# A change to a kernel

A Trainium2 kernel in Tile for eight cores. Each change is traced through the code before it is run; then its result is given, and at the end why.

## The inputs

From the reference program:

~~~python
D_MODEL = 1024
BATCH = 1
SEQ = 1024
DEPTH = 1
CHUNK = 64
N_MIXERS = 3
RMS_EPS = 1e-6
POOL_WINDOWS = (2, 4, 8, 16)
POOL_GROUPS = 4
POOL_GROUP_DIM = D_MODEL // POOL_GROUPS
GDN_HEADS = 8
GDN_HEAD_DIM = D_MODEL // GDN_HEADS
GDN_CONV = 4
FOX_HEADS = 8
FOX_HEAD_DIM = D_MODEL // FOX_HEADS
FOX_BLOCK = 128
MOE_GROUPS = 4
MOE_EXPERTS_PER_GROUP = 4
MOE_EXPERTS = MOE_GROUPS * MOE_EXPERTS_PER_GROUP
MOE_TOP_K = 2
MOE_D_FF = D_MODEL // 2
kernel_name = "hybrid_pool_gdn_fox_hmoe"
~~~

The reference program's inputs, by name, type and shape, before any split over the cores:

~~~text
x: bfloat16 [1, 1024, 1024]
norm_mix_g: bfloat16 [1, 1024]
norm_ffn_g: bfloat16 [1, 1024]
pool_w_in: bfloat16 [1, 1024, 1024]
pool_w_grp: bfloat16 [1, 4, 256, 256]
pool_scale: bfloat16 [1, 1024]
gdn_w_in: bfloat16 [0, 1024, 4112]
gdn_conv_w: bfloat16 [0, 4, 3072]
gdn_a_log: bfloat16 [0, 8]
gdn_dt_bias: bfloat16 [0, 8]
gdn_norm_g: bfloat16 [0, 128]
gdn_w_out: bfloat16 [0, 1024, 1024]
fox_w_in: bfloat16 [0, 1024, 4104]
fox_b_f: bfloat16 [0, 8]
fox_q_norm_g: bfloat16 [0, 128]
fox_k_norm_g: bfloat16 [0, 128]
fox_w_out: bfloat16 [0, 1024, 1024]
moe_w_group: bfloat16 [1, 1024, 4]
moe_b_group: bfloat16 [1, 4]
moe_w_router: bfloat16 [1, 1024, 16]
moe_b_router: bfloat16 [1, 16]
moe_w_gate: bfloat16 [1, 16, 1024, 512]
moe_w_up: bfloat16 [1, 16, 1024, 512]
moe_w_down: bfloat16 [1, 16, 512, 1024]
~~~

## The kernel

This version passes the check below.

~~~python
import ml_dtypes
import numpy as np
from contextlib import ExitStack
import concourse.bass as bass
import concourse.tile as tile
from concourse import mybir
from concourse.masks import make_identity
from concourse.replica_groups import CoreAddress, get_dma_mask_from_physical, logical_to_physical_core_id
F32 = mybir.dt.float32
BF16 = mybir.dt.bfloat16
U32 = mybir.dt.uint32
I32 = mybir.dt.int32
ACT = mybir.ActivationFunctionType
ALU = mybir.AluOpType
AX = mybir.AxisListType
ENG = mybir.EngineType
CAP = 32
QCOL = ((0, 256), (256, 512), (512, 768), (768, 1024))
NQ = len(QCOL)
EPS = 1e-6
WINDOWS = (2, 4, 8, 16)
def input_shard_spec():
    ax = ("core_a", "core_b", "hbm")
    return {
        "moe_w_gate": (None, ax, None, None),
        "moe_w_up": (None, ax, None, None),
        "moe_w_down": (None, ax, None, None),
    }
BW = 128 + 16 + 16
def pool_tables():
    t = np.zeros((2, 128, 4, BW), np.float64)
    for v in range(2):
        for g, w in enumerate(WINDOWS):
            for i in range(128):
                n = min(i + 1, w) if v == 0 else w
                for r in range(max(0, i - w + 1), i + 1):
                    t[v, r, g, i] += 1.0 / n
                t[v, i, g, i] -= 1.0
            if v:
                for row in range(128):
                    for i in range(16):
                        if row % 16 - 16 > i - w:
                            t[v, row, g, 128 + i] = 1.0 / w
    b = t.astype(ml_dtypes.bfloat16)
    b[:, :, :, 144:160] = (t[:, :, :, 0:16] - b[:, :, :, 0:16].astype(np.float64)).astype(ml_dtypes.bfloat16)
    return b.reshape(2, 128, 4 * BW)
def kernel(tc, ins, outs):
    nc = tc.nc
    V, S, G, T, SP = nc.vector, nc.scalar, nc.gpsimd, nc.tensor, nc.sync
    x, out = ins["x"], outs[0]
    out2 = out[0] if len(out.shape) == 3 else out
    with ExitStack() as es:
        cst = es.enter_context(tc.sbuf_pool(name="cst", bufs=1))
        wrk = es.enter_context(tc.sbuf_pool(name="wrk", bufs=2))
        psp = es.enter_context(tc.psum_pool(name="psp", bufs=3))
        psx = es.enter_context(tc.psum_pool(name="psx", bufs=1))
        def sb(shape, dt, name):
            return cst.tile(shape, dt, name=name)
        def ps(shape, dt=F32):
            return psp.tile(shape, dt, name="ps", tag="ps")
        pas = [psx.tile([128, 2, 8, CAP], F32, name=f"pa{i}") for i in range(2)]
        pr = psx.tile([128, 20], F32, name="pr")
        pc = psx.tile([128, 1024], F32, name="pc")
        es.enter_context(tc.manual_schedule())
        xs = sb([128, 1024], BF16, "xs")
        xh = sb([16, 1024], BF16, "xh")
        win = [sb([128, 8, 256], BF16, f"win{g}") for g in range(4)]
        wgrp = sb([128, 4, 2, 256], BF16, "wgrp")
        win_v = ins["pool_w_in"][0].rearrange("(p k) c -> p k c", k=8)
        bt = sb([128, 4, BW], BF16, "bt")
        bt_d = nc.inline_tensor(pool_tables(), name="pool_tab")
        g1u = sb([128, 8], BF16, "g1u")
        row = sb([1, 1024], BF16, "row")
        vec = sb([128, 3, 8], BF16, "vec")
        wra = sb([128, 2, 8, 4], BF16, "wra")
        wrb = sb([128, 2, 8, 16], BF16, "wrb")
        bias = sb([128, 20], BF16, "bias")
        wg = [sb([128, 8, 512], BF16, f"wg{j}") for j in range(2)]
        wu = [sb([128, 8, 512], BF16, f"wu{j}") for j in range(2)]
        wd = [sb([128, 4, 1024], BF16, f"wd{j}") for j in range(2)]
        def load_win(g, k0=0, k1=8, eng=SP):
            eng.dma_start(out=win[g][:, k0:k1], in_=win_v[:, k0:k1, g * 256:(g + 1) * 256])
        def load_up(t, nm, j, eng):
            eng.dma_start(out=t[:].rearrange("p (g e) c -> p g (e c)", g=4),
                          in_=ins[nm][0, j].rearrange("(g p e) c -> p g (e c)", g=4, p=128))
        def load_dn(j, eng):
            eng.dma_start(out=wd[j][:], in_=ins["moe_w_down"][0, j].rearrange("(f p) c -> p f c", p=128))
        S.dma_start(out=g1u[:], in_=ins["norm_mix_g"][0].rearrange("(p k) -> p k", k=8))
        load_win(3, 0, 4, S)
        pid = SP.partition_id()
        SP.dma_start(out=xs[:], in_=x[0, bass.ds(pid * 128, 128), :])
        SP.dma_start(out=xh[:], in_=x[0, bass.ds(((pid + 7) % 8) * 128 + 112, 16), :])
        load_win(3, 4, 8)
        SP.dma_start(out=bt[:].rearrange("p g c -> p (g c)"), in_=bt_d[bass.ds((pid + 7) // 8, 1)].rearrange("v p c -> (v p) c"))
        load_win(2)
        SP.dma_start(out=wgrp[:], in_=ins["pool_w_grp"][0].rearrange("g (p e) c -> p g e c", e=2))
        load_win(1)
        load_win(0)
        load_up(wg[0], "moe_w_gate", 0, SP)
        load_up(wu[0], "moe_w_up", 0, SP)
        load_dn(0, SP)
        load_up(wg[1], "moe_w_gate", 1, SP)
        onesb = sb([128, 128], BF16, "onesb")
        V.memset(onesb[:], 1.0)
        wtile = sb([128, 512], BF16, "wtile")
        V.memset(wtile[:], 0.0)
        epst = sb([128, 1], F32, "epst")
        V.memset(epst[:], EPS)
        onef = sb([16, 128], F32, "onef")
        V.memset(onef[:], 1.0)
        warm = sb([128, 2], F32, "warm")
        S.activation(out=warm[:, 0:1], in_=epst[:], func=ACT.Sqrt)
        def dummy(n):
            for _ in range(n):
                pw = ps([128, 512])
                T.matmul(pw[:], lhsT=wtile[:, 0:128], rhs=wtile[:], start=True, stop=True)
        dummy(10)
        idb = sb([128, 128], BF16, "idb")
        G.affine_select(out=idb[:], in_=onesb[:], pattern=[[1, 128]], compare_op=ALU.is_equal,
                        fill=0.0, base=0, channel_multiplier=-1)
        rep = sb([16, 8, 16], F32, "rep")
        G.affine_select(out=rep[:], in_=onef[:].rearrange("p (a b) -> p a b", a=8), pattern=[[0, 8], [1, 16]],
                        compare_op=ALU.is_equal, fill=0.0, base=0, channel_multiplier=-1)
        G.dma_start(out=row[:], in_=ins["pool_scale"][:, :])
        G.dma_start(out=vec[:, 1, :].rearrange("p (g e) -> p g e", g=4), in_=ins["norm_ffn_g"][0].rearrange("(g p e) -> p g e", g=4, p=128))
        G.dma_start(out=vec[:, 2, :].rearrange("p (g e) -> p g e", g=4), in_=ins["pool_scale"][0].rearrange("(g p e) -> p g e", g=4, p=128))
        G.dma_start(out=wra[:, 1].rearrange("p (g e) c -> p g (e c)", g=4), in_=ins["moe_w_group"][0].rearrange("(g p e) c -> p g (e c)", g=4, p=128))
        G.dma_start(out=wrb[:, 1].rearrange("p (g e) c -> p g (e c)", g=4), in_=ins["moe_w_router"][0].rearrange("(g p e) c -> p g (e c)", g=4, p=128))
        G.dma_start(out=vec[:, 0, :], in_=ins["norm_ffn_g"][0].rearrange("(p k) -> p k", k=8))
        G.dma_start(out=wra[:, 0].rearrange("p k c -> p (k c)"), in_=ins["moe_w_group"][0].rearrange("(p k) c -> p (k c)", k=8))
        G.dma_start(out=wrb[:, 0].rearrange("p k c -> p (k c)"), in_=ins["moe_w_router"][0].rearrange("(p k) c -> p (k c)", k=8))
        G.dma_start(out=bias[:, 0:4], in_=ins["moe_b_group"][0:1, :].broadcast_to([128, 4]))
        G.dma_start(out=bias[:, 4:20], in_=ins["moe_b_router"][0:1, :].broadcast_to([128, 16]))
        upt = sb([128, 128], BF16, "upt")
        G.affine_select(out=upt[:], in_=onesb[:], pattern=[[1, 128]], compare_op=ALU.is_gt,
                        fill=0.0, base=0, channel_multiplier=-1)
        io16 = sb([128, 16], F32, "io16")
        G.iota(io16[:], pattern=[[1, 16]], base=0, channel_multiplier=0, allow_small_or_imprecise_dtypes=True)
        iosl = sb([128, CAP], BF16, "iosl")
        G.iota(iosl[:], pattern=[[1, CAP]], base=-128, channel_multiplier=0, allow_small_or_imprecise_dtypes=True)
        L8 = sb([128, 8], F32, "L8")
        V.memset(L8[:], -3.0e38)
        xr = [sb([128, 8, 8, CAP], BF16, f"xr{j}") for j in range(2)]
        yr0 = [sb([128, 2, 512], BF16, f"yr0{b}") for b in range(2)]
        yr1 = [sb([128, 2, c1 - c0], BF16, f"yr1{q}") for q, (c0, c1) in enumerate(QCOL)]
        og = [sb([128, 8, c1 - c0], BF16, f"og{q}") for q, (c0, c1) in enumerate(QCOL)]
        cr = sb([16, 8, 16], F32, "cr")
        V.memset(og[0][:], 0.0)
        for q in range(1, NQ):
            V.tensor_copy(og[q][:], og[0][:, :, 0:QCOL[q][1] - QCOL[q][0]])
        g1f = sb([128, 8], F32, "g1f")
        V.tensor_copy(g1f[:], g1u[:])
        pm = ps([128, 8, 128], BF16)
        ph = ps([128, 8, 16], BF16)
        for k in range(8):
            T.transpose(pm[:, k, :], xs[:, k::8], idb[:])
        for k in range(8):
            T.transpose(ph[:, k, :], xh[:, k::8], idb[0:16, 0:16])
        ss = sb([128, 2], F32, "ss")
        junk = sb([128, 1024], BF16, "junk")
        S.activation(out=junk[:], in_=xs[:], func=ACT.Square, accum_out=ss[:, 0:1])
        xg = sb([128, 8, 128], F32, "xg")
        xhi = sb([128, 8, 128], BF16, "xhi")
        xlo = sb([128, 8, 128], BF16, "xlo")
        xgh = sb([128, 8, 16], F32, "xgh")
        xhl = sb([128, 8, 32], BF16, "xhl")
        halves = (slice(0, 4), slice(4, 8))
        for kk in halves:
            V.tensor_tensor(out=xg[:, kk], in0=pm[:, kk], in1=g1f[:, kk].unsqueeze(2).broadcast_to([128, 4, 128]), op=ALU.mult)
            S.copy(xhi[:, kk], xg[:, kk])
        V.tensor_tensor(out=xgh[:], in0=ph[:], in1=g1f[:].unsqueeze(2).broadcast_to([128, 8, 16]), op=ALU.mult)
        G.tensor_copy(xhl[:, :, 0:16], xgh[:])
        G.tensor_tensor(out=xhl[:, :, 16:32], in0=xgh[:], in1=xhl[:, :, 0:16], op=ALU.subtract)
        for kk in halves:
            V.tensor_tensor(out=xlo[:, kk], in0=xg[:, kk], in1=xhi[:, kk], op=ALU.subtract)
        xT = sb([128, 8, 128], BF16, "xT")
        V.tensor_copy(xT[:], pm[:])
        S.activation(out=junk[0:16], in_=xh[:], func=ACT.Square, accum_out=ss[0:16, 1:2])
        prs = ps([128, 1])
        rs1 = sb([128, 2], F32, "rs1")
        def rstd1():
            T.matmul(prs[:], lhsT=rep[:].rearrange("p a b -> p (a b)"), rhs=ss[0:16, 1:2], start=True, stop=True)
            S.activation(out=rs1[:, 0:1], in_=ss[:, 0:1], func=ACT.Sqrt, bias=epst[:], scale=1.0 / 1024)
            S.activation(out=rs1[:, 1:2], in_=prs[:], func=ACT.Sqrt, bias=epst[:], scale=1.0 / 1024)
            V.reciprocal(out=rs1[:], in_=rs1[:])
        uh = sb([128, 4, 256], BF16, "uh")
        ul = sb([128, 4, 256], BF16, "ul")
        hh = sb([128, 4, 256], BF16, "hh")
        hl = sb([128, 4, 256], BF16, "hl")
        zh = sb([128, 4, 2, 128], BF16, "zh")
        zl = sb([128, 4, 2, 128], BF16, "zl")
        ssq = sb([128, 4], F32, "ssq")
        wgs = sb([128, 4, 2, 256], BF16, "wgs")
        pus = {g: pas[g % 2][:].rearrange("p i r c -> p i (r c)") for g in range(4)}
        def u_mm(g):
            pu = pus[g]
            for k in range(8):
                T.matmul(pu[:, 0], lhsT=xhi[:, k], rhs=win[g][:, k], start=(k == 0), stop=False)
            for k in range(8):
                T.matmul(pu[:, 0], lhsT=xlo[:, k], rhs=win[g][:, k], start=False, stop=(k == 7))
            for s in range(2):
                for j in range(4):
                    T.matmul(pu[32 * j:32 * j + 32, 1], lhsT=xhl[:, 4 * s + j], rhs=win[g][:, 4 * s + j],
                             start=(s == 0), stop=(s == 1))
        def u_ev(g):
            pu = pus[g]
            for i, (a, b) in enumerate(((uh, ul), (hh, hl))):
                S.activation(out=a[:, g], in_=pu[:, i], func=ACT.Copy, scale=rs1[:, i:i + 1])
                V.scalar_tensor_tensor(out=b[:, g], in0=pu[:, i], scalar=rs1[:, i:i + 1], in1=a[:, g],
                                       op0=ALU.mult, op1=ALU.subtract)
        def z_mm(g):
            pz = ps([128, 2, 128])
            for ct in range(2):
                T.matmul(pz[:, ct], lhsT=uh[:, g, ct::2], rhs=bt[:, g, 0:128], start=True, stop=False)
                T.matmul(pz[:, ct, 0:16], lhsT=hh[:, g, ct::2], rhs=bt[:, g, 128:144], start=False, stop=False)
                T.matmul(pz[:, ct, 0:16], lhsT=hl[:, g, ct::2], rhs=bt[:, g, 128:144], start=False, stop=False)
                if g:
                    T.matmul(pz[:, ct, 0:16], lhsT=uh[0:16, g, ct::2], rhs=bt[0:16, g, 144:160], start=False, stop=False)
                T.matmul(pz[:, ct], lhsT=ul[:, g, ct::2], rhs=bt[:, g, 0:128], start=False, stop=True)
            S.copy(zh[:, g], pz[:])
            V.tensor_tensor(out=zl[:, g], in0=pz[:], in1=zh[:, g], op=ALU.subtract)
        def y_mm(g):
            c = slice(g * 256, (g + 1) * 256)
            T.matmul(pc[:, c], lhsT=idb[:], rhs=xs[:, c], start=True, stop=False)
            for ct in range(2):
                T.matmul(pc[:, c], lhsT=zh[:, g, ct, :], rhs=wgs[:, g, ct, :], start=False, stop=(ct == 1))
            for ct in range(2):
                T.matmul(pr[:], lhsT=zh[:, g, ct, :], rhs=qh[:, g, ct, :], start=False, stop=False)
                T.matmul(pr[:], lhsT=zh[:, g, ct, :], rhs=ql[:, g, ct, :], start=False, stop=False)
                T.matmul(pr[:], lhsT=zl[:, g, ct, :], rhs=qh[:, g, ct, :], start=False, stop=(g == 0 and ct == 1))
            S.activation(out=junk[:, c], in_=pc[:, c], func=ACT.Square, accum_out=ssq[:, g:g + 1])
        vf = sb([128, 3, 8], F32, "vf")
        wf = sb([128, 2, 8, 20], F32, "wf")
        wh = sb([128, 2, 8, 20], BF16, "wh")
        wl = sb([128, 2, 8, 20], BF16, "wl")
        wgT = sb([128, 4, 2, 2, 128], BF16, "wgT")
        qh = sb([128, 4, 2, 20], BF16, "qh")
        ql = sb([128, 4, 2, 20], BF16, "ql")
        scb = sb([128, 1024], BF16, "scb")
        def scale_rows():
            for b in range(2):
                pb = ps([128, 512])
                T.matmul(pb[:], lhsT=onesb[0:1, :], rhs=row[:, b * 512:(b + 1) * 512], start=True, stop=True)
                S.copy(scb[:, b * 512:(b + 1) * 512], pb[:])
        def pool_prep():
            G.tensor_copy(vf[:], vec[:])
            G.tensor_tensor(out=vf[:, 2, :], in0=vf[:, 1, :], in1=vf[:, 2, :], op=ALU.mult)
            for i in (1, 0):
                vb = vf[:, 2 * i, :].unsqueeze(2)
                G.tensor_tensor(out=wf[:, i, :, 0:4], in0=wra[:, i], in1=vb.broadcast_to([128, 8, 4]), op=ALU.mult)
                G.tensor_tensor(out=wf[:, i, :, 4:20], in0=wrb[:, i], in1=vb.broadcast_to([128, 8, 16]), op=ALU.mult)
                G.tensor_copy(wh[:, i], wf[:, i])
                G.tensor_tensor(out=wl[:, i], in0=wf[:, i], in1=wh[:, i], op=ALU.subtract)
            for g in (3, 2, 1, 0):
                G.tensor_tensor(out=wgs[:, g], in0=wgrp[:, g],
                                in1=scb[:, g * 256:(g + 1) * 256].unsqueeze(1).broadcast_to([128, 2, 256]), op=ALU.mult)
        def q_tr(b):
            pt = ps([128, 2, 2, 2, 128], BF16)
            for i in range(2):
                for et in range(2):
                    for ct in range(2):
                        T.transpose(pt[:, i, et, ct, :], wgrp[:, 2 * b + i, ct, et::2], idb[:])
            if b:
                S.copy(wgT[:, 2 * b:2 * b + 2], pt[:])
            else:
                V.tensor_copy(wgT[:, 2 * b:2 * b + 2], pt[:])
        def q_mm():
            pq = ps([128, 4, 2, 20])
            for g in range(4):
                for ct in range(2):
                    for et in range(2):
                        for w in (wh, wl):
                            T.matmul(pq[:, g, ct, :], lhsT=wgT[:, g, et, ct, :], rhs=w[:, 1, 2 * g + et, :],
                                     start=(et == 0 and w is wh), stop=(et == 1 and w is wl))
            V.tensor_copy(qh[:], pq[:])
            V.tensor_tensor(out=ql[:], in0=pq[:], in1=qh[:], op=ALU.subtract)
        def prx():
            for k in range(8):
                T.matmul(pr[:], lhsT=xT[:, k], rhs=wh[:, 0, k, :], start=(k == 0), stop=False)
                T.matmul(pr[:], lhsT=xT[:, k], rhs=wl[:, 0, k, :], start=False, stop=False)
        scale_rows()
        pool_prep()
        u_mm(3)
        rstd1()
        u_ev(3)
        u_mm(2)
        u_ev(2)
        q_tr(1)
        q_tr(0)
        z_mm(3)
        u_mm(1)
        u_ev(1)
        q_mm()
        prx()
        z_mm(2)
        y_mm(3)
        u_mm(0)
        u_ev(0)
        z_mm(1)
        y_mm(2)
        z_mm(0)
        y_mm(1)
        y_mm(0)
        cc = es.enter_context(tc.collective(
            replica_groups=[list(range(8))],
            shared_outs=[t[:] for t in (*xr, *yr0, *yr1, *og, cr)],
            sems=5 + 2 + 2 * NQ))
        sems = cc.sems
        st = sb([128, 16], F32, "st")
        V.reduce_sum(out=st[:, 0:1], in_=ssq[:, 1:4], axis=AX.X)
        V.tensor_scalar(out=st[:, 1:2], in0=st[:, 0:1], scalar1=1.0 / 1024, scalar2=EPS, op0=ALU.mult, op1=ALU.add)
        rs2 = sb([128, 1], F32, "rs2")
        S.activation(out=rs2[:], in_=ssq[:, 0:1], func=ACT.Sqrt, bias=st[:, 1:2], scale=1.0 / 1024)
        V.reciprocal(out=rs2[:], in_=rs2[:])
        dummy(6)
        V.scalar_tensor_tensor(out=L8[:, 0:4], in0=pr[:, 0:4], scalar=rs2[:], in1=bias[:, 0:4], op0=ALU.mult, op1=ALU.add)
        L16 = sb([128, 16], F32, "L16")
        V.scalar_tensor_tensor(out=L16[:], in0=pr[:, 4:20], scalar=rs2[:], in1=bias[:, 4:20], op0=ALU.mult, op1=ALU.add)
        hn = sb([128, 1024], BF16, "hn")
        for b in range(2):
            S.activation(out=hn[:, b * 512:(b + 1) * 512], in_=pc[:, b * 512:(b + 1) * 512], func=ACT.Copy, scale=rs2[:])
        gm = sb([128, 8], F32, "gm")
        gi = sb([128, 8], U32, "gi")
        V.max(out=gm[:], in_=L8[:])
        V.max_index(out=gi[:], in_max=gm[:], in_values=L8[:])
        ne = sb([128, 4], F32, "ne")
        V.tensor_tensor(out=ne[:], in0=gi[:, 0:1].broadcast_to([128, 4]), in1=io16[:, 0:4], op=ALU.not_equal)
        el = sb([128, 16], F32, "el")
        V.scalar_tensor_tensor(out=el[:].rearrange("p (a b) -> p a b", a=4), in0=ne[:].unsqueeze(2).broadcast_to([128, 4, 4]),
                               scalar=-1.0e30, in1=L16[:].rearrange("p (a b) -> p a b", a=4), op0=ALU.mult, op1=ALU.add)
        em = sb([128, 8], F32, "em")
        ei = sb([128, 8], U32, "ei")
        V.max(out=em[:], in_=el[:])
        V.max_index(out=ei[:], in_max=em[:], in_values=el[:])
        oh = sb([128, 2, 16], F32, "oh")
        V.tensor_tensor(out=oh[:], in0=ei[:, 0:2].unsqueeze(2).broadcast_to([128, 2, 16]),
                        in1=io16[:].unsqueeze(1).broadcast_to([128, 2, 16]), op=ALU.is_equal)
        sel = sb([128, 16], BF16, "sel")
        V.tensor_tensor(out=sel[:], in0=oh[:, 0], in1=oh[:, 1], op=ALU.add)
        pp = ps([128, 32])
        T.matmul(pp[:, 0:16], lhsT=upt[:], rhs=sel[:], start=True, stop=True)
        T.matmul(pp[:, 16:32], lhsT=onesb[:], rhs=sel[:], start=True, stop=True)
        posm = sb([128, 16], BF16, "posm")
        V.scalar_tensor_tensor(out=posm[:], in0=sel[:], scalar=-128.0, in1=pp[:, 0:16], op0=ALU.mult, op1=ALU.add)
        S1 = sb([128, 2, 8, CAP], BF16, "S1")
        pv = posm[:].rearrange("p (s j) -> p j s", j=2)
        for j in range(2):
            V.tensor_tensor(out=S1[:, j], in0=pv[:, j].unsqueeze(2).broadcast_to([128, 8, CAP]),
                            in1=iosl[:].unsqueeze(1).broadcast_to([128, 8, CAP]), op=ALU.is_equal)
        cs = sb([16, 16], F32, "cs")
        S.copy(cs[:], pp[0:16, 16:32])
        cc.remote_dma_broadcast_einops(cr[:], cs[:], remote_sem=sems[4], repeat="R p e -> S p R e")
        ds_ = [sb([128, 8, 8, CAP], BF16, f"ds{j}") for j in range(2)]
        g2f = vf[:, 1, :]
        for j in range(2):
            for a in range(4):
                pd = ps([128, 2, 8, CAP])
                for e in range(2):
                    T.matmul(pd[:, e], lhsT=hn[:, a * 256 + e:(a + 1) * 256:2], rhs=S1[:, j], start=True, stop=True)
                k = 2 * a
                if a % 2 == 0:
                    V.tensor_tensor(out=ds_[j][:, :, k:k + 2, :].rearrange("p s e c -> p e s c"), in0=pd[:],
                                    in1=g2f[:, k:k + 2].unsqueeze(2).unsqueeze(3).broadcast_to([128, 2, 8, CAP]), op=ALU.mult)
                else:
                    for e in range(2):
                        S.activation(out=ds_[j][:, :, k + e, :], in_=pd[:, e], func=ACT.Copy, scale=g2f[:, k + e:k + e + 1])
                if a % 2:
                    kk = slice(2 * a - 2, 2 * a + 2)
                    cc.remote_dma_broadcast_einops(xr[j][:, :, kk, :].rearrange("p r k c -> p r (k c)"),
                                                   ds_[j][:, :, kk, :].rearrange("p s k c -> p s (k c)"),
                                                   remote_sem=sems[2 * j + a // 2], rearrange="R p S f -> S p R f")
        load_up(wu[1], "moe_w_up", 1, S)
        load_dn(1, S)
        h32 = sb([128, 1024], F32, "h32")
        for b in range(2):
            V.tensor_copy(h32[:, b * 512:(b + 1) * 512], pc[:, b * 512:(b + 1) * 512])
        cc.wait_inc(sems[4], 16, acquire=[cr[:]])
        for j in range(2):
            for a in range(2):
                cc.wait_inc(sems[2 * j + a], 16, acquire=[xr[j][:, :, 4 * a:4 * a + 4, :]])
        cm = sb([16, 16], F32, "cm")
        V.tensor_reduce(out=cm[:], in_=cr[:].rearrange("p r e -> p e r"), axis=AX.X, op=ALU.max)
        ci = sb([16, 16], I32, "ci")
        V.tensor_scalar(out=ci[:], in0=cm[:], scalar1=float(CAP), scalar2=1.0, op0=ALU.min, op1=ALU.max)
        tpid = T.partition_id()
        sin, sout = [], []
        dummy(10)
        for j in range(2):
            n = T.value_load(ci[0:1, bass.ds(tpid * 2 + j, 1)], min_val=1, max_val=CAP)
            ri, ro = T.shape_register(2 * j), T.shape_register(2 * j + 1)
            T.move_shape([ri, ro], [[(1, n), (8 * CAP, 8)], [(1, n), (CAP, 8)]])
            sin.append(ri)
            sout.append(ro)
        ex = sb([128, 32], F32, "ex")
        V.tensor_scalar(out=st[:, 2:3], in0=gm[:, 0:1], scalar1=-1.0, scalar2=None, op0=ALU.mult)
        V.tensor_scalar(out=st[:, 3:4], in0=em[:, 0:1], scalar1=-1.0, scalar2=None, op0=ALU.mult)
        S.activation(out=ex[:, 0:4], in_=L8[:, 0:4], func=ACT.Exp, bias=st[:, 2:3], accum_out=st[:, 4:5])
        S.activation(out=ex[:, 16:32], in_=el[:], func=ACT.Exp, bias=st[:, 3:4])
        S.activation(out=st[:, 5:6], in_=em[:, 1:2], func=ACT.Exp, bias=st[:, 3:4])
        S.activation(out=warm[:, 1:2], in_=st[:, 5:6], func=ACT.Silu)
        V.tensor_scalar(out=st[:, 6:7], in0=st[:, 5:6], scalar1=1.0, scalar2=st[:, 4:5], op0=ALU.add, op1=ALU.mult)
        V.reciprocal(out=st[:, 7:8], in_=st[:, 6:7])
        gt = sb([128, 16], F32, "gt")
        V.scalar_tensor_tensor(out=gt[:], in0=ex[:, 16:32], scalar=st[:, 7:8], in1=sel[:], op0=ALU.mult, op1=ALU.mult)
        Gm = sb([128, 2, 2, 8, 16], BF16, "Gm")
        gtv = gt[:].rearrange("p (s j) -> p j s", j=2)
        for j in range(2):
            for h in range(2):
                G.tensor_tensor(out=Gm[:, j, h], in0=S1[:, j, :, 16 * h:16 * h + 16],
                                in1=gtv[:, j].unsqueeze(2).broadcast_to([128, 8, 16]), op=ALU.mult)
        GT = sb([128, 4, 128], BF16, "GT")
        hh_ = [sb([128, 4, 2, 8, 16], BF16, f"hx{j}") for j in range(2)]
        def gate_up(j, f):
            fc = slice(f * 128, (f + 1) * 128)
            pa = pas[f % 2]
            for i, wt in enumerate((wg[j], wu[j])):
                for k in range(8):
                    T.matmul(pa[:, i].shape_from_register(sout[j]), lhsT=wt[:, k, fc],
                             rhs=xr[j][:, :, k, :].shape_from_register(sin[j]), start=(k == 0), stop=(k == 7))
            sl = wrk.tile([128, 8, CAP], F32, name="sl")
            S.activation(out=sl[:], in_=pa[:, 0], func=ACT.Silu)
            V.tensor_tensor(out=hh_[j][:, f].rearrange("p h r c -> p r h c"),
                            in0=sl[:].rearrange("p r (h c) -> p r h c", h=2),
                            in1=pa[:, 1].rearrange("p r (h c) -> p r h c", h=2), op=ALU.mult)
        ys0 = [sb([128, 2, 512], BF16, f"ys0{b}") for b in range(2)]
        ys1 = [sb([128, 2, c1 - c0], BF16, f"ys1{q}") for q, (c0, c1) in enumerate(QCOL)]
        os_ = [sb([128, c1 - c0], BF16, f"os{q}") for q, (c0, c1) in enumerate(QCOL)]
        out_v = out2.rearrange("(r p) c -> p r c", p=128)
        def give_back(j, src, dst, sem):
            cc.remote_dma_broadcast_einops(dst[:].rearrange("p a c -> p (a c)"), src[:].rearrange("p a c -> p (a c)"),
                                           remote_sem=sem, rearrange="R (S a) f -> S (R a) f")
            cc.wait_inc(sem, 16, acquire=[dst[:]])
        def down0(b):
            for h in range(2):
                py = ps([128, 512])
                for f in range(4):
                    T.matmul(py[:], lhsT=hh_[0][:, f, h].rearrange("p r c -> p (r c)"), rhs=wd[0][:, f, b * 512:(b + 1) * 512],
                             start=(f == 0), stop=(f == 3))
                if h == 0:
                    V.tensor_copy(ys0[b][:, h, :], py[:])
                else:
                    S.copy(ys0[b][:, h, :], py[:])
            give_back(0, ys0[b], yr0[b], sems[5 + b])
        def combine0(b):
            pb = ps([128, 512])
            for h in range(2):
                T.matmul(pb[:], lhsT=GT[:, h, :], rhs=yr0[b][:, h, :], start=(h == 0), stop=(h == 1))
            V.tensor_tensor(out=h32[:, b * 512:(b + 1) * 512], in0=pb[:], in1=h32[:, b * 512:(b + 1) * 512], op=ALU.add)
        def down1(q):
            c0, c1 = QCOL[q]
            py = ps([128, 2, c1 - c0])
            for h in range(2):
                for f in range(4):
                    T.matmul(py[:, h], lhsT=hh_[1][:, f, h].rearrange("p r c -> p (r c)"), rhs=wd[1][:, f, c0:c1],
                             start=(f == 0), stop=(f == 3))
                if h == 0:
                    V.tensor_copy(ys1[q][:, h, :], py[:, h])
                else:
                    S.copy(ys1[q][:, h, :], py[:, h])
            give_back(1, ys1[q], yr1[q], sems[7 + q])
        def combine1(q):
            c0, c1 = QCOL[q]
            for h in range(2):
                T.matmul(pc[:, c0:c1], lhsT=GT[:, 2 + h, :], rhs=yr1[q][:, h, :], start=(h == 0), stop=(h == 1))
            V.tensor_tensor(out=os_[q][:], in0=pc[:, c0:c1], in1=h32[:, c0:c1], op=ALU.add)
            so = sems[7 + NQ + q]
            for arm in tc.SwitchCoreId([ENG.Pool], n=128):
                me = arm.logical % 8
                base = arm.logical - me
                phys = [logical_to_physical_core_id(base + r, 0) for r in range(8)]
                masks = [get_dma_mask_from_physical(phys[r], phys[0]) for r in range(8)]
                if me == 0:
                    cc.wait_inc(so, sum(bin(m).count("1") for m in masks[1:]), acquire=[og[q][:]])
                else:
                    a0 = CoreAddress.from_physical(phys[0])
                    cc.remote_dma(og[q][:, me, :], os_[q][:], remote_sem=so, pid=a0.pnc, routing_id=a0.rid,
                                  dma_engine_mask=masks[me])
            SP.dma_start(out=out_v[:, 0, c0:c1], in_=os_[q][:])
            SP.dma_start(out=out_v[:, 1:8, c0:c1], in_=og[q][:, 1:8, :])
        for f in range(4):
            gate_up(0, f)
        pg = ps([128, 4, 128], BF16)
        for j in range(2):
            for h in range(2):
                T.transpose(pg[:, 2 * j + h, :], Gm[:, j, h].rearrange("p s c -> p (s c)"), idb[:])
        V.tensor_copy(GT[:], pg[:])
        down0(0)
        down0(1)
        for f in range(4):
            gate_up(1, f)
            if f >= 2:
                combine0(f - 2)
        for q in range(NQ):
            down1(q)
            if q >= 2:
                combine1(q - 2)
        combine1(NQ - 2)
        combine1(NQ - 1)
~~~

## The check

Each version is built for the chip and then run in the instruction-level simulator with its race detector on. The run must end, and the outputs must be finite and agree with the reference within bounds. A version can fail by a data race, a semaphore race, a deadlock, NaN or inf, wrong values, a read of memory that it has not written, or a refusal by the build. The simulator fills memory that was never written with NaN and refuses most reads of bytes that still belong to an earlier tile. Tile gives a tile its slot at its first write; tiles of one tag take their slots in the order in which the code first writes them, while other ready work may be reordered; a deadlock over slots is found when the kernel is built. The race detector takes semaphore waits and drains, with what follows from them, as order. Queue order serves between TensorE's matmuls and transposes, except in the row-tile case below; on another engine it does not order a compute instruction's write after an earlier compute instruction's read, whatever the distance. It also counts as data races, when nothing orders them, two engines on one PSUM bank and 32-partition quadrant, reads included; two matmuls from different row tiles of one tiling mode into one bank and quadrant; and two Pool instructions in which different Q7 cores both read or both write the same 16 partitions, the cores being counted from each operand's start partition. A wait on an engine's compute instruction covers its earlier compute instructions. Most reads of SBUF or PSUM bytes last written under another tensor's name are refused, padding included.

## Change 1, to the kernel above

~~~diff
--- before.py
+++ after.py
@@ -15,7 +15,7 @@
 AX = mybir.AxisListType
 ENG = mybir.EngineType
 CAP = 32
-QCOL = ((0, 256), (256, 512), (512, 768), (768, 1024))
+QCOL = ((0, 320), (320, 640), (640, 896), (896, 1024))
 NQ = len(QCOL)
 EPS = 1e-6
 WINDOWS = (2, 4, 8, 16)
@@ -71,9 +71,9 @@
         bt_d = nc.inline_tensor(pool_tables(), name="pool_tab")
         g1u = sb([128, 8], BF16, "g1u")
         row = sb([1, 1024], BF16, "row")
-        vec = sb([128, 3, 8], BF16, "vec")
-        wra = sb([128, 2, 8, 4], BF16, "wra")
-        wrb = sb([128, 2, 8, 16], BF16, "wrb")
+        vec = sb([128, 2, 8], BF16, "vec")
+        wra = sb([128, 8, 4], BF16, "wra")
+        wrb = sb([128, 8, 16], BF16, "wrb")
         bias = sb([128, 20], BF16, "bias")
         wg = [sb([128, 8, 512], BF16, f"wg{j}") for j in range(2)]
         wu = [sb([128, 8, 512], BF16, f"wu{j}") for j in range(2)]
@@ -85,8 +85,11 @@
                           in_=ins[nm][0, j].rearrange("(g p e) c -> p g (e c)", g=4, p=128))
         def load_dn(j, eng):
             eng.dma_start(out=wd[j][:], in_=ins["moe_w_down"][0, j].rearrange("(f p) c -> p f c", p=128))
+        gpe = "(g p e) -> p g e"
         S.dma_start(out=g1u[:], in_=ins["norm_mix_g"][0].rearrange("(p k) -> p k", k=8))
+        S.dma_start(out=vec[:, 0].rearrange("p (g e) -> p g e", g=4), in_=ins["norm_ffn_g"][0].rearrange(gpe, g=4, p=128))
         load_win(3, 0, 4, S)
+        S.dma_start(out=vec[:, 1].rearrange("p (g e) -> p g e", g=4), in_=ins["pool_scale"][0].rearrange(gpe, g=4, p=128))
         pid = SP.partition_id()
         SP.dma_start(out=xs[:], in_=x[0, bass.ds(pid * 128, 128), :])
         SP.dma_start(out=xh[:], in_=x[0, bass.ds(((pid + 7) % 8) * 128 + 112, 16), :])
@@ -99,7 +102,6 @@
         load_up(wg[0], "moe_w_gate", 0, SP)
         load_up(wu[0], "moe_w_up", 0, SP)
         load_dn(0, SP)
-        load_up(wg[1], "moe_w_gate", 1, SP)
         onesb = sb([128, 128], BF16, "onesb")
         V.memset(onesb[:], 1.0)
         wtile = sb([128, 512], BF16, "wtile")
@@ -114,21 +116,16 @@
             for _ in range(n):
                 pw = ps([128, 512])
                 T.matmul(pw[:], lhsT=wtile[:, 0:128], rhs=wtile[:], start=True, stop=True)
-        dummy(10)
+        dummy(7)
+        G.dma_start(out=wra[:].rearrange("p (g e) c -> p g (e c)", g=4), in_=ins["moe_w_group"][0].rearrange("(g p e) c -> p g (e c)", g=4, p=128))
+        G.dma_start(out=wrb[:].rearrange("p (g e) c -> p g (e c)", g=4), in_=ins["moe_w_router"][0].rearrange("(g p e) c -> p g (e c)", g=4, p=128))
+        G.dma_start(out=row[:], in_=ins["pool_scale"][:, :])
         idb = sb([128, 128], BF16, "idb")
         G.affine_select(out=idb[:], in_=onesb[:], pattern=[[1, 128]], compare_op=ALU.is_equal,
                         fill=0.0, base=0, channel_multiplier=-1)
         rep = sb([16, 8, 16], F32, "rep")
         G.affine_select(out=rep[:], in_=onef[:].rearrange("p (a b) -> p a b", a=8), pattern=[[0, 8], [1, 16]],
                         compare_op=ALU.is_equal, fill=0.0, base=0, channel_multiplier=-1)
-        G.dma_start(out=row[:], in_=ins["pool_scale"][:, :])
-        G.dma_start(out=vec[:, 1, :].rearrange("p (g e) -> p g e", g=4), in_=ins["norm_ffn_g"][0].rearrange("(g p e) -> p g e", g=4, p=128))
-        G.dma_start(out=vec[:, 2, :].rearrange("p (g e) -> p g e", g=4), in_=ins["pool_scale"][0].rearrange("(g p e) -> p g e", g=4, p=128))
-        G.dma_start(out=wra[:, 1].rearrange("p (g e) c -> p g (e c)", g=4), in_=ins["moe_w_group"][0].rearrange("(g p e) c -> p g (e c)", g=4, p=128))
-        G.dma_start(out=wrb[:, 1].rearrange("p (g e) c -> p g (e c)", g=4), in_=ins["moe_w_router"][0].rearrange("(g p e) c -> p g (e c)", g=4, p=128))
-        G.dma_start(out=vec[:, 0, :], in_=ins["norm_ffn_g"][0].rearrange("(p k) -> p k", k=8))
-        G.dma_start(out=wra[:, 0].rearrange("p k c -> p (k c)"), in_=ins["moe_w_group"][0].rearrange("(p k) c -> p (k c)", k=8))
-        G.dma_start(out=wrb[:, 0].rearrange("p k c -> p (k c)"), in_=ins["moe_w_router"][0].rearrange("(p k) c -> p (k c)", k=8))
         G.dma_start(out=bias[:, 0:4], in_=ins["moe_b_group"][0:1, :].broadcast_to([128, 4]))
         G.dma_start(out=bias[:, 4:20], in_=ins["moe_b_router"][0:1, :].broadcast_to([128, 16]))
         upt = sb([128, 128], BF16, "upt")
@@ -144,45 +141,45 @@
         yr0 = [sb([128, 2, 512], BF16, f"yr0{b}") for b in range(2)]
         yr1 = [sb([128, 2, c1 - c0], BF16, f"yr1{q}") for q, (c0, c1) in enumerate(QCOL)]
         og = [sb([128, 8, c1 - c0], BF16, f"og{q}") for q, (c0, c1) in enumerate(QCOL)]
-        cr = sb([16, 8, 16], F32, "cr")
-        V.memset(og[0][:], 0.0)
-        for q in range(1, NQ):
-            V.tensor_copy(og[q][:], og[0][:, :, 0:QCOL[q][1] - QCOL[q][0]])
+        cr = sb([16, 8, 2], F32, "cr")
         g1f = sb([128, 8], F32, "g1f")
         V.tensor_copy(g1f[:], g1u[:])
         pm = ps([128, 8, 128], BF16)
         ph = ps([128, 8, 16], BF16)
+        px = ps([128, 8, 128], BF16)
         for k in range(8):
             T.transpose(pm[:, k, :], xs[:, k::8], idb[:])
         for k in range(8):
             T.transpose(ph[:, k, :], xh[:, k::8], idb[0:16, 0:16])
+        for k in range(8):
+            T.transpose(px[:, k, :], xs[:, k // 2 * 256 + k % 2:k // 2 * 256 + 256:2], idb[:])
         ss = sb([128, 2], F32, "ss")
         junk = sb([128, 1024], BF16, "junk")
         S.activation(out=junk[:], in_=xs[:], func=ACT.Square, accum_out=ss[:, 0:1])
-        xg = sb([128, 8, 128], F32, "xg")
         xhi = sb([128, 8, 128], BF16, "xhi")
         xlo = sb([128, 8, 128], BF16, "xlo")
         xgh = sb([128, 8, 16], F32, "xgh")
         xhl = sb([128, 8, 32], BF16, "xhl")
-        halves = (slice(0, 4), slice(4, 8))
-        for kk in halves:
-            V.tensor_tensor(out=xg[:, kk], in0=pm[:, kk], in1=g1f[:, kk].unsqueeze(2).broadcast_to([128, 4, 128]), op=ALU.mult)
-            S.copy(xhi[:, kk], xg[:, kk])
-        V.tensor_tensor(out=xgh[:], in0=ph[:], in1=g1f[:].unsqueeze(2).broadcast_to([128, 8, 16]), op=ALU.mult)
+        rs1 = sb([128, 2], F32, "rs1")
+        V.tensor_tensor(out=xhi[:, 0:4], in0=pm[:, 0:4], in1=g1f[:, 0:4].unsqueeze(2).broadcast_to([128, 4, 128]), op=ALU.mult)
+        for k in range(4, 8):
+            S.activation(out=xhi[:, k], in_=pm[:, k], func=ACT.Copy, scale=g1f[:, k:k + 1])
+        for k in range(8):
+            if k == 4:
+                V.tensor_tensor(out=xgh[:], in0=ph[:], in1=g1f[:].unsqueeze(2).broadcast_to([128, 8, 16]), op=ALU.mult)
+            V.scalar_tensor_tensor(out=xlo[:, k], in0=pm[:, k], scalar=g1f[:, k:k + 1], in1=xhi[:, k], op0=ALU.mult, op1=ALU.subtract)
         G.tensor_copy(xhl[:, :, 0:16], xgh[:])
         G.tensor_tensor(out=xhl[:, :, 16:32], in0=xgh[:], in1=xhl[:, :, 0:16], op=ALU.subtract)
-        for kk in halves:
-            V.tensor_tensor(out=xlo[:, kk], in0=xg[:, kk], in1=xhi[:, kk], op=ALU.subtract)
-        xT = sb([128, 8, 128], BF16, "xT")
-        V.tensor_copy(xT[:], pm[:])
+        S.activation(out=rs1[:, 0:1], in_=ss[:, 0:1], func=ACT.Sqrt, bias=epst[:], scale=1.0 / 1024)
+        V.reciprocal(out=rs1[:, 0:1], in_=rs1[:, 0:1])
         S.activation(out=junk[0:16], in_=xh[:], func=ACT.Square, accum_out=ss[0:16, 1:2])
         prs = ps([128, 1])
-        rs1 = sb([128, 2], F32, "rs1")
-        def rstd1():
+        xT = sb([128, 8, 128], BF16, "xT")
+        def rstd_halo():
             T.matmul(prs[:], lhsT=rep[:].rearrange("p a b -> p (a b)"), rhs=ss[0:16, 1:2], start=True, stop=True)
-            S.activation(out=rs1[:, 0:1], in_=ss[:, 0:1], func=ACT.Sqrt, bias=epst[:], scale=1.0 / 1024)
             S.activation(out=rs1[:, 1:2], in_=prs[:], func=ACT.Sqrt, bias=epst[:], scale=1.0 / 1024)
-            V.reciprocal(out=rs1[:], in_=rs1[:])
+            V.reciprocal(out=rs1[:, 1:2], in_=rs1[:, 1:2])
+            V.tensor_copy(xT[:], px[:])
         uh = sb([128, 4, 256], BF16, "uh")
         ul = sb([128, 4, 256], BF16, "ul")
         hh = sb([128, 4, 256], BF16, "hh")
@@ -191,23 +188,34 @@
         zl = sb([128, 4, 2, 128], BF16, "zl")
         ssq = sb([128, 4], F32, "ssq")
         wgs = sb([128, 4, 2, 256], BF16, "wgs")
-        pus = {g: pas[g % 2][:].rearrange("p i r c -> p i (r c)") for g in range(4)}
         def u_mm(g):
-            pu = pus[g]
-            for k in range(8):
-                T.matmul(pu[:, 0], lhsT=xhi[:, k], rhs=win[g][:, k], start=(k == 0), stop=False)
-            for k in range(8):
-                T.matmul(pu[:, 0], lhsT=xlo[:, k], rhs=win[g][:, k], start=False, stop=(k == 7))
-            for s in range(2):
-                for j in range(4):
-                    T.matmul(pu[32 * j:32 * j + 32, 1], lhsT=xhl[:, 4 * s + j], rhs=win[g][:, 4 * s + j],
-                             start=(s == 0), stop=(s == 1))
-        def u_ev(g):
-            pu = pus[g]
-            for i, (a, b) in enumerate(((uh, ul), (hh, hl))):
-                S.activation(out=a[:, g], in_=pu[:, i], func=ACT.Copy, scale=rs1[:, i:i + 1])
-                V.scalar_tensor_tensor(out=b[:, g], in0=pu[:, i], scalar=rs1[:, i:i + 1], in1=a[:, g],
+            pu = pas[g % 2][:].rearrange("p i r c -> p (i r c)")[:, 0:256]
+            pv = ps([128, 256])
+            def own():
+                for k in range(8):
+                    T.matmul(pu, lhsT=xhi[:, k], rhs=win[g][:, k], start=(k == 0), stop=False)
+                for k in range(8):
+                    T.matmul(pu, lhsT=xlo[:, k], rhs=win[g][:, k], start=False, stop=(k == 7))
+            def halo():
+                for s in range(2):
+                    for j in range(4):
+                        T.matmul(pv[32 * j:32 * j + 32], lhsT=xhl[:, 4 * s + j], rhs=win[g][:, 4 * s + j],
+                                 start=(s == 0), stop=(s == 1))
+            def ev(i, p, a, b):
+                S.activation(out=a[:, g], in_=p, func=ACT.Copy, scale=rs1[:, i:i + 1])
+                V.scalar_tensor_tensor(out=b[:, g], in0=p, scalar=rs1[:, i:i + 1], in1=a[:, g],
                                        op0=ALU.mult, op1=ALU.subtract)
+            if g == 3:
+                own()
+                halo()
+                ev(0, pu, uh, ul)
+                rstd_halo()
+                ev(1, pv[:], hh, hl)
+            else:
+                halo()
+                own()
+                ev(1, pv[:], hh, hl)
+                ev(0, pu, uh, ul)
         def z_mm(g):
             pz = ps([128, 2, 128])
             for ct in range(2):
@@ -229,7 +237,7 @@
                 T.matmul(pr[:], lhsT=zh[:, g, ct, :], rhs=ql[:, g, ct, :], start=False, stop=False)
                 T.matmul(pr[:], lhsT=zl[:, g, ct, :], rhs=qh[:, g, ct, :], start=False, stop=(g == 0 and ct == 1))
             S.activation(out=junk[:, c], in_=pc[:, c], func=ACT.Square, accum_out=ssq[:, g:g + 1])
-        vf = sb([128, 3, 8], F32, "vf")
+        vf = sb([128, 2, 8], F32, "vf")
         wf = sb([128, 2, 8, 20], F32, "wf")
         wh = sb([128, 2, 8, 20], BF16, "wh")
         wl = sb([128, 2, 8, 20], BF16, "wl")
@@ -244,11 +252,11 @@
                 S.copy(scb[:, b * 512:(b + 1) * 512], pb[:])
         def pool_prep():
             G.tensor_copy(vf[:], vec[:])
-            G.tensor_tensor(out=vf[:, 2, :], in0=vf[:, 1, :], in1=vf[:, 2, :], op=ALU.mult)
+            G.tensor_tensor(out=vf[:, 1, :], in0=vf[:, 0, :], in1=vf[:, 1, :], op=ALU.mult)
             for i in (1, 0):
-                vb = vf[:, 2 * i, :].unsqueeze(2)
-                G.tensor_tensor(out=wf[:, i, :, 0:4], in0=wra[:, i], in1=vb.broadcast_to([128, 8, 4]), op=ALU.mult)
-                G.tensor_tensor(out=wf[:, i, :, 4:20], in0=wrb[:, i], in1=vb.broadcast_to([128, 8, 16]), op=ALU.mult)
+                vb = vf[:, i, :].unsqueeze(2)
+                G.tensor_tensor(out=wf[:, i, :, 0:4], in0=wra[:], in1=vb.broadcast_to([128, 8, 4]), op=ALU.mult)
+                G.tensor_tensor(out=wf[:, i, :, 4:20], in0=wrb[:], in1=vb.broadcast_to([128, 8, 16]), op=ALU.mult)
                 G.tensor_copy(wh[:, i], wf[:, i])
                 G.tensor_tensor(out=wl[:, i], in0=wf[:, i], in1=wh[:, i], op=ALU.subtract)
             for g in (3, 2, 1, 0):
@@ -281,21 +289,16 @@
         scale_rows()
         pool_prep()
         u_mm(3)
-        rstd1()
-        u_ev(3)
         u_mm(2)
-        u_ev(2)
+        z_mm(3)
         q_tr(1)
         q_tr(0)
-        z_mm(3)
         u_mm(1)
-        u_ev(1)
+        z_mm(2)
         q_mm()
         prx()
-        z_mm(2)
         y_mm(3)
         u_mm(0)
-        u_ev(0)
         z_mm(1)
         y_mm(2)
         z_mm(0)
@@ -347,11 +350,12 @@
         for j in range(2):
             V.tensor_tensor(out=S1[:, j], in0=pv[:, j].unsqueeze(2).broadcast_to([128, 8, CAP]),
                             in1=iosl[:].unsqueeze(1).broadcast_to([128, 8, CAP]), op=ALU.is_equal)
-        cs = sb([16, 16], F32, "cs")
-        S.copy(cs[:], pp[0:16, 16:32])
-        cc.remote_dma_broadcast_einops(cr[:], cs[:], remote_sem=sems[4], repeat="R p e -> S p R e")
+        cs = sb([16, 8, 2], F32, "cs")
+        V.tensor_scalar(out=cs[:].rearrange("p s j -> p (s j)"), in0=pp[0:16, 16:32], scalar1=float(CAP), scalar2=1.0,
+                        op0=ALU.min, op1=ALU.max)
+        cc.remote_dma_broadcast_einops(cr[:], cs[:], remote_sem=sems[4], rearrange="R p S f -> S p R f")
         ds_ = [sb([128, 8, 8, CAP], BF16, f"ds{j}") for j in range(2)]
-        g2f = vf[:, 1, :]
+        g2f = vf[:, 0, :]
         for j in range(2):
             for a in range(4):
                 pd = ps([128, 2, 8, CAP])
@@ -369,28 +373,29 @@
                     cc.remote_dma_broadcast_einops(xr[j][:, :, kk, :].rearrange("p r k c -> p r (k c)"),
                                                    ds_[j][:, :, kk, :].rearrange("p s k c -> p s (k c)"),
                                                    remote_sem=sems[2 * j + a // 2], rearrange="R p S f -> S p R f")
-        load_up(wu[1], "moe_w_up", 1, S)
-        load_dn(1, S)
-        h32 = sb([128, 1024], F32, "h32")
-        for b in range(2):
-            V.tensor_copy(h32[:, b * 512:(b + 1) * 512], pc[:, b * 512:(b + 1) * 512])
         cc.wait_inc(sems[4], 16, acquire=[cr[:]])
         for j in range(2):
             for a in range(2):
                 cc.wait_inc(sems[2 * j + a], 16, acquire=[xr[j][:, :, 4 * a:4 * a + 4, :]])
-        cm = sb([16, 16], F32, "cm")
-        V.tensor_reduce(out=cm[:], in_=cr[:].rearrange("p r e -> p e r"), axis=AX.X, op=ALU.max)
-        ci = sb([16, 16], I32, "ci")
-        V.tensor_scalar(out=ci[:], in0=cm[:], scalar1=float(CAP), scalar2=1.0, op0=ALU.min, op1=ALU.max)
-        tpid = T.partition_id()
-        sin, sout = [], []
+        ci = sb([1, 2], I32, "ci")
+        V.tensor_reduce(out=ci[:], in_=cr[0:1].rearrange("p r e -> p e r"), axis=AX.X, op=ALU.max)
+        h32 = sb([128, 1024], F32, "h32")
+        for b in range(2):
+            V.tensor_copy(h32[:, b * 512:(b + 1) * 512], pc[:, b * 512:(b + 1) * 512])
+        consts = {}
+        for v in (1, 8, CAP, 8 * CAP):
+            consts[v] = T.alloc_register(f"c{v}")
+            T.reg_mov(consts[v], v)
+        sin, sout = [T.shape_register(2 * j) for j in range(2)], [T.shape_register(2 * j + 1) for j in range(2)]
         dummy(10)
+        c1, c8 = consts[1], consts[8]
+        shapes = []
         for j in range(2):
-            n = T.value_load(ci[0:1, bass.ds(tpid * 2 + j, 1)], min_val=1, max_val=CAP)
-            ri, ro = T.shape_register(2 * j), T.shape_register(2 * j + 1)
-            T.move_shape([ri, ro], [[(1, n), (8 * CAP, 8)], [(1, n), (CAP, 8)]])
-            sin.append(ri)
-            sout.append(ro)
+            n = T.alloc_register(f"n{j}")
+            T.reg_load(n, ci[0:1, j:j + 1])
+            shapes.append([(c1, n), (consts[8 * CAP], c8), (c1, c1), (c1, c1)])
+            shapes.append([(c1, n), (consts[CAP], c8), (c1, c1), (c1, c1)])
+        T.move_shape([sin[0], sout[0], sin[1], sout[1]], shapes)
         ex = sb([128, 32], F32, "ex")
         V.tensor_scalar(out=st[:, 2:3], in0=gm[:, 0:1], scalar1=-1.0, scalar2=None, op0=ALU.mult)
         V.tensor_scalar(out=st[:, 3:4], in0=em[:, 0:1], scalar1=-1.0, scalar2=None, op0=ALU.mult)
@@ -398,6 +403,9 @@
         S.activation(out=ex[:, 16:32], in_=el[:], func=ACT.Exp, bias=st[:, 3:4])
         S.activation(out=st[:, 5:6], in_=em[:, 1:2], func=ACT.Exp, bias=st[:, 3:4])
         S.activation(out=warm[:, 1:2], in_=st[:, 5:6], func=ACT.Silu)
+        load_up(wg[1], "moe_w_gate", 1, S)
+        load_up(wu[1], "moe_w_up", 1, S)
+        load_dn(1, S)
         V.tensor_scalar(out=st[:, 6:7], in0=st[:, 5:6], scalar1=1.0, scalar2=st[:, 4:5], op0=ALU.add, op1=ALU.mult)
         V.reciprocal(out=st[:, 7:8], in_=st[:, 6:7])
         gt = sb([128, 16], F32, "gt")
@@ -448,35 +456,36 @@
             V.tensor_tensor(out=h32[:, b * 512:(b + 1) * 512], in0=pb[:], in1=h32[:, b * 512:(b + 1) * 512], op=ALU.add)
         def down1(q):
             c0, c1 = QCOL[q]
-            py = ps([128, 2, c1 - c0])
             for h in range(2):
+                py = ps([128, c1 - c0])
                 for f in range(4):
-                    T.matmul(py[:, h], lhsT=hh_[1][:, f, h].rearrange("p r c -> p (r c)"), rhs=wd[1][:, f, c0:c1],
+                    T.matmul(py[:], lhsT=hh_[1][:, f, h].rearrange("p r c -> p (r c)"), rhs=wd[1][:, f, c0:c1],
                              start=(f == 0), stop=(f == 3))
                 if h == 0:
-                    V.tensor_copy(ys1[q][:, h, :], py[:, h])
+                    V.tensor_copy(ys1[q][:, h, :], py[:])
                 else:
-                    S.copy(ys1[q][:, h, :], py[:, h])
+                    S.copy(ys1[q][:, h, :], py[:])
             give_back(1, ys1[q], yr1[q], sems[7 + q])
         def combine1(q):
             c0, c1 = QCOL[q]
+            pf = ps([128, c1 - c0])
             for h in range(2):
-                T.matmul(pc[:, c0:c1], lhsT=GT[:, 2 + h, :], rhs=yr1[q][:, h, :], start=(h == 0), stop=(h == 1))
-            V.tensor_tensor(out=os_[q][:], in0=pc[:, c0:c1], in1=h32[:, c0:c1], op=ALU.add)
+                T.matmul(pf[:], lhsT=GT[:, 2 + h, :], rhs=yr1[q][:, h, :], start=(h == 0), stop=(h == 1))
+            V.tensor_tensor(out=os_[q][:], in0=pf[:], in1=h32[:, c0:c1], op=ALU.add)
             so = sems[7 + NQ + q]
-            for arm in tc.SwitchCoreId([ENG.Pool], n=128):
+            for arm in tc.SwitchCoreId([ENG.Pool, ENG.SP], n=128):
                 me = arm.logical % 8
                 base = arm.logical - me
                 phys = [logical_to_physical_core_id(base + r, 0) for r in range(8)]
                 masks = [get_dma_mask_from_physical(phys[r], phys[0]) for r in range(8)]
                 if me == 0:
                     cc.wait_inc(so, sum(bin(m).count("1") for m in masks[1:]), acquire=[og[q][:]])
+                    SP.dma_start(out=out_v[:, 0, c0:c1], in_=os_[q][:])
+                    SP.dma_start(out=out_v[:, 1:8, c0:c1], in_=og[q][:, 1:8, :])
                 else:
                     a0 = CoreAddress.from_physical(phys[0])
                     cc.remote_dma(og[q][:, me, :], os_[q][:], remote_sem=so, pid=a0.pnc, routing_id=a0.rid,
                                   dma_engine_mask=masks[me])
-            SP.dma_start(out=out_v[:, 0, c0:c1], in_=os_[q][:])
-            SP.dma_start(out=out_v[:, 1:8, c0:c1], in_=og[q][:, 1:8, :])
         for f in range(4):
             gate_up(0, f)
         pg = ps([128, 4, 128], BF16)
@@ -492,7 +501,5 @@
                 combine0(f - 2)
         for q in range(NQ):
             down1(q)
-            if q >= 2:
-                combine1(q - 2)
-        combine1(NQ - 2)
-        combine1(NQ - 1)
+        for q in range(NQ):
+            combine1(q)
~~~

### Trace

1. The diff, hunk by hunk.
 - `QCOL` becomes widths 320, 320, 256, 128. It sizes `yr1`, `og`, `ys1`, `os_` and the last-phase PSUM tiles.
 - `vec`, `wra` and `wrb` lose one layout. The loads of `vec` move to S, those of `wra` and `wrb` stay on G, and `wg[1]` is loaded late on S. `dummy(10)` becomes `dummy(7)`.
 - The `og` memset and copies go, and `cr` becomes [16, 8, 2].
 - A third transposed tile `px` (tag `ps`) feeds `xT`. `xg` goes, and `xhi`/`xlo` come straight from `pm`. `rs1` is computed in two parts.
 - `u_mm` keeps own rows in `pas[g % 2]` columns 0:256. The halo moves to `pv`, tag `ps`. `u_ev` folds in and the call order changes.
 - `vf` and `pool_prep` are reindexed.
 - `cs` is clipped on V and sent by destination. `ci` is [1, 2], read with `reg_load`. Four shape registers are set in one `move_shape`.
 - `down1` uses one `ps` tile per h, and `combine1` uses `pf` instead of `pc`.
 - The output DMAs move into the core 0 arm. `combine1` runs after all `down1`.

2. Layout of the router operands. `px[:, k]` takes columns `k // 2 * 256 + k % 2` in steps of 2. For k = 0 these are 0, 2, ...; for k = 5 they are 513, 515, ...; for k = 7 they end at 1023. With d = g*256 + 2p + e, k is 2g + e, the layout of the `(g p e)` loads. `wf[:, 0]` multiplies by `vf[:, 0]`, the norm, and `wf[:, 1]` by `vf[:, 1]`, norm times scale. `g2f = vf[:, 0, :]` is the same norm as before. Values agree.

3. Do the three `ps` slots suffice? `pm`, `ph` and `px` fill them. `pb` of `scale_rows` needs one: the last readers of `pm` and `ph` are the `xlo` and `xgh` lines, both written earlier, so two slots come free. After the `scb` copies, `pv` takes one, and `prs` is first written in `rstd_halo`. Live at that point are `px`, `pv` and `prs`: three. `xT` then releases `px`, the Sqrt releases `prs`, and `ev(1, ...)` releases `pv`. Any slot in the free pool serves, so no wait closes a cycle.

4. Banks. `pas` take 2, `pr` 1, `pc` 2 and `ps` 3, which is 8 of 2 KiB. A `pf` or `py` of 320 fp32 is 1280 bytes, inside one bank. Columns 320:640 would have crossed a `pc` bank at 512, but `combine1` no longer writes `pc`.

5. Counts. `cs` column s*2 + j matches the `(s j)` split of `posm`, and `pp[:, 16:32]` is the same on every partition because `onesb` is all ones. Core S receives eight pairs. The maximum of clipped counts equals the clipped maximum, so n lies in 1..32. `move_shape` receives registers 0, 1, 2, 3 with input strides 256 and output strides 32, each with count 8, as before, padded with (1, 1). The local name `c1` in `down1` and `combine1` shadows the register, so neither disturbs the other.

6. Output. `og` is now read only by the me == 0 arm, on rows 1:8, which the seven `remote_dma` calls write and `wait_inc` acquires. Row 0 is never read. The old code sent other cores' own rows into row 0 of their output, so their output was not the answer there either. Whether their output is inspected is not printed.

7. Removed writes in PSUM. Which bytes of `pas[i]` did the old `u_mm` write? `pu = pus[g]` was [p, 2, 256]. `pu[:, 0]` took the own rows and `pu[:, 1]`, by four column tiles of 32 partitions, took the halo. Over g = 3, 2, 1, 0 all 512 columns of both banks were written. The new line is `pu = pas[g % 2][:].rearrange("p i r c -> p (i r c)")[:, 0:256]`, so only i = 0 is written. The halo is now in `pv`, a different tile in a different bank.

8. Who else writes `pas[.][:, 1]` before it is read? Only `gate_up` names `pas` again. Its up-projection writes `pa[:, i].shape_from_register(sout[j])` with i = 1. That pattern is n elements at step 1, eight times at step 32: for rank r, columns 256 + 32r .. 256 + 32r + n - 1. Then `V.tensor_tensor(... in1=pa[:, 1].rearrange("p r (h c) -> p r h c", h=2) ...)` reads all 8 x 32 columns.

9. A trip by numbers. The sequence has 1024 tokens, 128 per core, each choosing 2 of 16 experts, so a rank sends about 16 tokens to an expert. n is the maximum over eight ranks, ordinarily between 20 and 31. At n = 24, f = 0 writes columns 256..279, 288..311, and so on in `pas[0]`; columns 280..287 and their seven counterparts have had no writer. f = 1 meets the same in `pas[1]`; f = 2, 3 return to the same two banks with the same n. Could n be 32 everywhere? That needs some rank to send at least 32 of its 128 tokens to each of the sixteen experts, and one rank makes only 256 choices; a full set of such counts is not plausible.

10. Does another line close it? A `start=True` matmul clears written-bits over its zero region, not data, as the Trainium skill's PSUM page states, so it leaves those columns as they were. The i = 0 half is safe: u columns 0:256 left finite values, so `sl` is finite. The i = 1 half holds the never-written fill. `dummy` writes go to the `ps` banks and cannot help.

11. What follows if the read returned its fill: NaN times `sl` lands in `hh_[0]`, becomes rows of `ys0`, and meets zero weights in `GT`; zero times NaN is NaN. So the unused slots are not harmless, although no token selects them.

12. Forecast. Slots, layouts, counts and register order close. The fault is the lost initialisation of `pas[.][:, 1]`: the product in `gate_up` at j = 0, f = 0 reads PSUM columns that nothing has written, on every schedule and on practically every core. It is expected to be met as a read of unwritten memory; the same bytes would otherwise surface as NaN.

Verdict before the run: it reads memory that it has not written, or goes out of bounds (chance of passing: 4 in 100).

### Result

The version read memory that it had not written, or went out of bounds.

~~~text
concourse.bass_interp.WorkerFailure: Worker process crashed during simulation: 1 (exit code 1), 2 (exit code 1), 3 (exit code 1), 4 (exit code 1), 5 (exit code 1), 6 (exit code 1), 7 (exit code 1), 8 (exit code 1)
Worker 1 raised RuntimeError: Attempt to read data for psum tensor pa0_106 (id: 1) accessed memory that's partially uninitialized
(The other workers' errors are in this exception's `raised`, and on stderr.)
~~~

## Trying a fix

Steps 7 to 9 found this fault: `pa0_106`, called partially uninitialized by worker 1, is `pas[0]`, which `gate_up(0, 0)` reads. Both `pas` tiles need their i = 1 half written first; one memset each supplies that and keeps the halo in `pv`.

~~~diff
--- before.py
+++ after.py
@@ -138,4 +138,6 @@
         L8 = sb([128, 8], F32, "L8")
         V.memset(L8[:], -3.0e38)
+        for i in range(2):
+            V.memset(pas[i][:, 1], 0.0)
         xr = [sb([128, 8, 8, CAP], BF16, f"xr{j}") for j in range(2)]
         yr0 = [sb([128, 2, 512], BF16, f"yr0{b}") for b in range(2)]
~~~

Every column that the up-projection leaves out now holds zero, and `start=True` clears bits, not data. The u columns already cover i = 0. The memsets share a bank with `u_mm`, but Tile orders VectorE and TensorE there, and no space or slot is added. The larger risk is a fault hidden until now in the later code: the register shapes, or the output DMAs that only core 0 still issues. Chance of passing: 87 in 100.

The patched version passed the check.

The run confirms that writing the i = 1 half of both `pas` tiles closes the refused read; the patched version was not run on a chip. The patch cures the fault and gives up no part of the change. The forecast's "now holds zero" is too wide: at j = 1 a smaller n leaves j = 0 products there, also finite. Zeroing in `gate_up` would serve too.

## Why change 1 failed

The rule comes from the check: most reads of memory that the version has not written fail, this product's among them, and a register-set matmul pattern writes only the columns its count names. Before the change the halo matmuls into `pu[:, 1]` protected the product's full-width read. The slots beyond n need only finite values, since their weights in `GT` are zero.

On a chip nothing stops the read. The Trainium skill's PSUM page says data persists from the previous kernel, so leftovers decode as whatever they are: finite ones vanish against zero weights, while NaN or inf bits would spoil outputs (not run).

The trace in hindsight. The forecast was right, and steps 7 to 9 decided it. Recounted, n = 24 leaves 280 to 287 for rank 0, and the `ps` slots, the eight banks and the strides 256 and 32 agree with the code. Step 9 is weak in two places. Its range "ordinarily between 20 and 31" is a guess, and its 256 choices of one rank do not bound all sixteen experts, since different ranks may supply the maxima. Nor would all sixteen be needed: n = 32 at j = 0 alone, one expert per core, would have filled both banks before j = 1. The failing run settles that doubt for worker 1, whose error is this read; the other seven crashed too, but their errors are not printed. The patched version passed with the slots, layouts, register shapes and output arms of the change in place.

To carry over. When a change narrows an early writer of a shared PSUM tile, check whether a later reader takes the whole tile while its own matmuls write only a register-set part of it.
